# A layer with RWKV mixing, causal and cross attention, and feed-forward

A Trainium2 kernel in raw Bass, and a series of changes to it. Each change is traced through the code, then its result is given.

Weights arrive by DMA as units in the three slots of `raw`, and each unit is taken as two halves. The scalar engine's `split_hi` and the vector engine's `split_lo` turn half `s` into a rounded part and a rest in slot `s % NSPLIT` of `w_hi` and `w_lo`, and the tensor engine multiplies with three matmuls per step. Halves are counted on `hi_done` and `lo_done`; `load_unit` waits for both counts before it refills a slot of `raw`, and `quarter` on the tensor engine waits for them before it reads a half. These dense quarters fill gaps between the steps of the recurrent mixer and the attention heads, whose buffers `s0` to `s4`, `AR`, `X` and `U` pass between engines under semaphores. Gpsimd builds the masks and constants, loads the gate weights and sums some squares.

## The inputs

The reference program's inputs, by name, type and shape:

~~~text
x: float32 [1, 256, 1024]
mem: float32 [1, 256, 1024]
norm_mix: float32 [1, 1024]
w_in: float32 [1, 1024, 3328]
rwkv_mu: float32 [1, 1792]
rwkv_w0: float32 [1, 512]
rwkv_w_up: float32 [1, 64, 512]
rwkv_a0: float32 [1, 512]
rwkv_a_up: float32 [1, 64, 512]
rwkv_g_up: float32 [1, 128, 512]
rwkv_k_k: float32 [1, 512]
rwkv_k_a: float32 [1, 512]
rwkv_r_k: float32 [1, 8, 64]
rwkv_ln_w: float32 [1, 512]
rwkv_ln_b: float32 [1, 512]
w_mix_out: float32 [1, 1024, 1024]
norm_xattn: float32 [1, 1024]
norm_mem: float32 [1, 1024]
w_xq: float32 [1, 1024, 1024]
w_xkv: float32 [1, 1024, 2048]
w_xo: float32 [1, 1024, 1024]
norm_ffn: float32 [1, 1024]
w_ff1: float32 [1, 1024, 4096]
w_ff2: float32 [1, 4096, 1024]
norm_final: float32 [1024]
~~~

## The kernel

This version passes the check below. Parts that the changes do not touch are left out, as marked.

~~~python
import math
from contextlib import ExitStack
import concourse.bass as bass
from concourse import mybir
D, T, M = 1024, 256, 256
KT = D // 128
RW, NH, HD = 512, 8, 64
NP = RW // 128
CH, BLK = 32, 16
NCH = T // CH
NG = 4
DECAY = math.exp(-0.5)
GN_EPS, NORM_EPS = 64e-5, 1e-6
XH, XD = 4, 256
NF = 8
NT = T // 128
NRAW, NSPLIT = 3, 3
NEG = -1e30
PARAMS = [("norm_mix", 8), ("norm_mem", 8), ("norm_xattn", 8), ("norm_ffn", 8), ("norm_final", 8),
          ("rwkv_mu", 14), ("rwkv_w0", 4), ("rwkv_a0", 4), ("rwkv_k_k", 4), ("rwkv_k_a", 4),
          ("rwkv_r_k", 4), ("rwkv_ln_w", 4), ("rwkv_ln_b", 4)]
ROW = {}
for _n, _c in PARAMS:
    ROW[_n] = sum(c for _, c in ROW.values()), _c
NROW = sum(c for _, c in PARAMS)
# ... lines 26 to 42 left out
UNITS = units()
OUTS = []
# ... lines 45 to 47 left out
OUT_OF_HALF = {_s: _o for _o, _x in enumerate(OUTS) for _s in range(_x[1], _x[2] + 1)}
FIRST = {_x[3]: _o for _o, _x in reversed(list(enumerate(OUTS)))}
KIND = {_x[3]: [_o for _o, _y in enumerate(OUTS) if _y[3] == _x[3]] for _x in OUTS}
LAST = {_x[3]: _o for _o, _x in enumerate(OUTS)}
QUARTERS = []
# ... lines 53 to 56 left out
                     ((0, 0), (2, 0), (0, 1), (1, 0), (1, 1), (2, 1), (3, 0), (3, 1))]
    elif UNITS[_u][0] in ("mv", "xv"):
        QUARTERS += [(2 * _u + _i, _p) for _p in range(2) for _i in range(2)]
    elif _u == len(UNITS) - 1:
        QUARTERS += [(2 * _u + _i, _p) for _p in range(2) for _i in range(2)]
    elif UNITS[_u][4] != 1 or _late is None:
        QUARTERS += [(2 * _u + _i, _p) for _i in range(2) for _p in range(2)]
BEGUN, DONE = {}, {}
for _q, (_s, _) in enumerate(QUARTERS):
    BEGUN.setdefault(_s, _q)
    DONE[_s] = _q
ENDS = {DONE[_x[2]]: _o for _o, _x in enumerate(OUTS)}
AFTER = {_q + 1: _o for _q, _o in ENDS.items()}
def nth(o):
    return sum(x[3] == OUTS[o][3] for x in OUTS[:o])
FILL_START = 3
FILL_EARLY = 3, 2, 1, 1, 4, 1, 1, 0, 0, 1, 0, 2, 1, 2, 3, 3, 3, 2
FILL_GROUP = ((1, 1, 0, 1, 1, 1, 0, 1, 1, 1),
              (2, 1, 1, 1, 1, 1, 2, 1, 1, 1),
              (0, 0, 0, 1, 1, 1, 0, 0, 0, 0),
              (3, 0, 0, 1, 0, 1, 1, 0, 0, 1))
FILL_PHI = 1, 1
FILL_STATE = 0, 1, 2, 1, 1, 2, 1
FILL_END = 2, 1, 1, 0, 0
FILL_MIX = 1, 0, 1, 0
FILL_CROSS = (1, 3, 0, 1), (2, 1, 1, 1), (1, 2, 1, 1), (0, 1, 1, 1), (1, 1, 0, 0)
def in_order(do):
    step = [0]
    def moba():
        i, part = divmod(step[0], 3)
        step[0] += 1
# ... lines 88 to 162 left out
PHASE = {_x[3]: 2 * (_x[2] + 1) for _x in OUTS}
# ... lines 164 to 190 left out
def build(nc, io, out):
    f32, f32r = mybir.dt.float32, mybir.dt.float32r
    ALU, ACT, AX = mybir.AluOpType, mybir.ActivationFunctionType, mybir.AxisListType
    ctx = ExitStack()
    with ctx:
        def sb(name, shape, dt=f32):
            return ctx.enter_context(nc.sbuf_tensor(name, shape, dt))
        def sem(name):
            return ctx.enter_context(nc.semaphore(name))
        def flat(x):
            return x.rearrange("p a t -> p (a t)")
        def by_token(x):
            return flat(x).rearrange("p (n c) -> p n c", n=NT)
# ... lines 204 to 224 left out
        AR = sb("AR", [128, NP, NT, 2, 128])
        btok = sb("btok", [128, NT, RW])
        U = sb("U", [128, 2 * NH, 128])
        X = sb("X", [128, 4, 512])
# ... lines 229 to 248 left out
        PHI = flat(X[:, :, :])[:, 0:6 * 256].rearrange("p (c h k) -> p c h k", c=6, h=NP)
# ... lines 250 to 253 left out
        gate_up = AR[:, 0, :, :, :].rearrange("p n a t -> p (n a t)")
        xqT = zT[:, 0:8, :]
        sq_out = neu[:, :, :, :].rearrange("p a b c -> p (a b c)")[:, 0:D]
        diagonal = [x.rearrange("p (n c) -> p n c", n=NT) for x in (prob[:, 1, :], probT[:, 0, :])]
        square, square_sum = s1[:, 0:2, :], s2[:, 0:2, :]
        h_tok, ostage = xval, by_token(xkey[:, :, :])
        gain_out, hid_sq = flat(s0[:, :, :]), flat(s3[:, :, :]).rearrange("p (n c) -> p n c", n=2)
        fin = sb("fin", [128, 10])
        r_sq, sq_sum, first_sum, root = fin[:, 0:2], fin[:, 2:6], fin[:, 6:8], fin[:, 8:10]
        bank = [ctx.enter_context(nc.psum_tensor(f"bank{i}", [128, 512], f32)) for i in range(8)]
        B, dense_bank = bank[0:6], bank[6:8]
        out_acc = [[bank[2 * n + j] for j in range(2)] for n in range(NT)]
        raw_in = [sem(f"raw_in{i}") for i in range(NRAW)]
        x_in, mem_in, mix_in = [sem("x_in0"), sem("x_in1")], sem("mem_in"), sem("mix_in")
        act_sums, act_root, dve_diag, pe_spread_rms = sem("act_sums"), sem("act_root"), sem("dve_diag"), sem("pe_spread_rms")
        dve_copy, act_rest, act_factor, dve_tails, dve_R = (
            sem(n) for n in ("dve_copy", "act_rest", "act_factor", "dve_tails", "dve_R"))
        params_in, lora_in, gate_in, out_done = sem("params_in"), sem("lora_in"), sem("gate_in"), sem("out_done")
        hi_done, lo_done, dense_mm, out_taken = sem("hi_done"), sem("lo_done"), sem("dense_mm"), sem("out_taken")
        pool_const, pool_link, act_link, dve_link = sem("pool_const"), sem("pool_link"), sem("act_link"), sem("dve_link")
        pe_params, dve_params = sem("pe_params"), sem("dve_params")
        pe_load, act_op, dve_op = sem("pe_load"), sem("act_op"), sem("dve_op")
        pe_square, pool_square = sem("pe_square"), sem("pool_square")
        act_rms, dve_rms = sem("act_rms"), sem("dve_rms")
        act_hidden, dve_hidden = sem("act_hidden"), sem("dve_hidden")
        dve_shift, act_gates, pe_lora, act_lora = sem("dve_shift"), sem("act_gates"), sem("pe_lora"), sem("act_lora")
        dve_sums, act_exp = sem("dve_sums"), sem("act_exp")
        act_kk, pe_kk, dve_kk, act_kkroot, dve_kkinv = sem("act_kk"), sem("pe_kk"), sem("dve_kk"), sem("act_kkroot"), sem("dve_kkinv")
        pe_spread, dve_kk_all, dve_A, dve_B = sem("pe_spread"), sem("dve_kk_all"), sem("dve_A"), sem("dve_B")
        dve_keys, dve_reads = sem("dve_keys"), sem("dve_reads")
        pe_bonus, dve_bonus = sem("pe_bonus"), sem("dve_bonus")
        pe_btok, act_btok, dve_ktok, pe_vtok, act_vtok = sem("pe_btok"), sem("act_btok"), sem("dve_ktok"), sem("pe_vtok"), sem("act_vtok")
        pe_mats, dve_mats, pe_nmat, dve_nmat = sem("pe_mats"), sem("dve_mats"), sem("pe_nmat"), sem("dve_nmat")
        pe_pow2, act_pow2, dve_pow2 = sem("pe_pow2"), sem("act_pow2"), sem("dve_pow2")
# ... lines 288 to 307 left out
        def gain(name, k):
            return par[:, ROW[name][0] + k:ROW[name][0] + k + 1]
        def pair(x):
            return x.rearrange("p (a t) -> p a t", a=2)
        def quad(x):
            return x.rearrange("p (a t) -> p a t", a=4)
        def rows(h):
            return slice(HD * (h % 2), HD * (h % 2) + HD)
        def cols(h):
            return slice(HD * h, HD * h + HD)
        def unit_of(g, j):
            return g // 2, 4 * (g % 2) + j
        def tokens_of(n):
            return slice(128 * n, 128 * n + 128)
        def split_views(s):
            u, i = divmod(s, 2)
            k = 8
            r = raw[:, u % NRAW, :].rearrange("p (k c) -> p k c", k=8)[:, :, 128 * i:128 * i + 128]
            if UNITS[u][0] == "f2":
                k, r = 2, raw[:, u % NRAW, :].rearrange("p (k c) -> p k c", k=4)[:, 2 * i:2 * i + 2, :]
            if UNITS[u][0] in ("mv", "xv"):
                k, r = 4, raw[:, u % NRAW, :].rearrange("p (k c) -> p k c", k=8)[:, 4 * i:4 * i + 4, :]
            return r, lambda w: w[:, s % NSPLIT, :].rearrange("p (k c) -> p k c", k=k)
        def head_no(who, h):
            return h if who == "m" else NH + h
        def reach(who, n):
            return 128 if who == "m" and n == 0 else 256
        def op_no(what, j):
            return {"x": 0, "mem": 4, "mix": 8, "xo": 12}[what] + j
        def load_bank(m, q):
            return B[q] if m == 0 else B[4 + q % 2]
        block = ctx.enter_context(nc.Block())
        @block.sync
        def _(sp):
            sp.dma_start(prow[0:8, :], io["norm_mix"].rearrange("l (r p) -> (l r) p", p=128)).then_inc(mix_in, 16)
            x = io["x"].rearrange("b (n p) d -> p (b n) d", p=128)
            for half in range(2):
                c = slice(512 * half, 512 * half + 512)
                sp.dma_start(stage[0][:, :, c], x[:, :, c]).then_inc(x_in[half], 16)
            def load_unit(u):
                what, src, r, c, _ = UNITS[u]
                if u >= NRAW:
                    sp.wait_ge(hi_done, 2 * (u - NRAW) + 2)
                    sp.wait_ge(lo_done, 2 * (u - NRAW) + 2)
                w = io[src].rearrange("l (k p) n -> p (l k) n", p=128)
                k, n = (4, 512) if what == "f2" else (8, 256)
                sp.dma_start(raw[:, u % NRAW, :].rearrange("p (k c) -> p k c", k=k),
                             w[:, r:r + k, c:c + n]).then_inc(raw_in[u % NRAW], 16)
            load_unit(0)
            for name, (r, c) in ROW.items():
                if name != "norm_mix":
                    v = io[name]
                    v = v.rearrange("l h d -> (l h d)") if len(v.shape) == 3 else \
                        v.rearrange("l d -> (l d)") if len(v.shape) == 2 else v
                    sp.dma_start(prow[r:r + c, :], v.rearrange("(r p) -> r p", p=128)).then_inc(params_in, 16)
            sp.dma_start(lora_up[0:64, :], io["rwkv_w_up"].rearrange("l r c -> (l r) c")).then_inc(lora_in, 16)
            sp.dma_start(lora_up[64:128, :], io["rwkv_a_up"].rearrange("l r c -> (l r) c")).then_inc(lora_in, 16)
            sp.dma_start(stage[1], io["mem"].rearrange("b (n p) d -> p (b n) d", p=128)).then_inc(mem_in, 16)
            for u in range(1, len(UNITS)):
                load_unit(u)
                if u == len(UNITS) - 8:
                    sp.wait_ge(dve_gate, 4)
                    sp.dma_start(gain_out, io["norm_final"].unsqueeze(0).to_broadcast([128, D])).then_inc(gain_in, 16)
            o = out.rearrange("b (n p) d -> p (b n) d", p=128)
            for n in range(NT):
                for j, done in enumerate((act_final, dve_final)):
                    c = slice(512 * j, 512 * j + 512)
                    sp.wait_ge(done, n + 1)
                    sp.dma_start(o[:, n, c], ostage[:, n, c]).then_inc(out_done, 16)
            sp.wait_ge(out_done, 64)
        @block.gpsimd
        def _(pool):
            n = [0]
            def link(ins):
                n[0] += 1
                ins.then_inc(pool_link, 1)
                pool.wait_ge(pool_link, n[0])
            def select(ap, pattern, base, cm, op=ALU.is_ge, fill=0.0):
                link(nc.gpsimd.affine_select(out=ap, in_=ap, compare_op=op, fill=fill, base=base,
                                             pattern=pattern, channel_multiplier=cm))
            link(nc.gpsimd.memset(ident[:, :], 0.0))
            select(ident[:, :], [[-1, 128]], 0, 1, ALU.not_equal, 1.0)
            nc.gpsimd.memset(eps[:, 0:1], NORM_EPS)
            nc.gpsimd.memset(ones[:, :], 1.0 / D).then_inc(pool_const, 1)
            for t, v in ((hblock, 1.0 / HD), (maskX, 1.0), (mask_d, 1.0), (mask_n, 1.0), (ind, 1.0), (indT, 1.0),
                         (causal, 0.0)):
# ... lines 394 to 401 left out
            select(ind[:, :, :], [[-128, NP], [HD, 8]], HD - 1, -1)
            it = indT[:, :, :].rearrange("j n (b k) -> j n b k", b=2)
            select(it, [[-2, NP], [-1, 2], [0, HD]], 0, 1, ALU.is_equal)
            for part in range(4):
                m = maskX[:, part, :]
                select(m, [[1, 128]], 0 if part % 2 else -1, -1)
                select(m.rearrange("p (c r) -> p c r", r=CH), [[-CH, 128 // CH], [0, CH]], 0, 1)
            for m, sign in ((mask_d, -1), (mask_n, 1)):
                select(m[:, :], [[-sign, 128]], -1, sign)
                mb = m[:, :].rearrange("p (c r) -> p c r", r=BLK)
                select(mb, [[-BLK, 128 // BLK], [0, BLK]], 0, 1)
                select(mb, [[BLK, 128 // BLK], [0, BLK]], BLK - 1, -1)
            link(nc.gpsimd.tensor_tensor(maskX[:, 0, :], maskX[:, 0, :], mask_d[:, :], ALU.subtract))
            nc.gpsimd.affine_select(out=causal[:, :, :], in_=causal[:, :, :], compare_op=ALU.is_ge, fill=NEG, base=0,
                                    pattern=[[128, NT], [-1, 256]], channel_multiplier=1).then_inc(pool_const, 1)
            pool.wait_ge(dve_q, NG)
            pool.dma_start(gate_up, io["rwkv_g_up"].rearrange("l r c -> (l r) c")).then_inc(gate_in, 16)
            for count, what in enumerate(("mix", "xo")):
                for j in range(4):
                    pool.wait_ge(out_taken, FIRST[what] + j + 1)
                    if j == 0 and count:
                        pool.wait_ge(pe_square, 1)
                    h = hT[:, 2 * j:2 * j + 2, :]
                    if j == 0:
                        link(nc.gpsimd.tensor_tensor(square_sum, h, h, ALU.mult))
                        continue
                    link(nc.gpsimd.tensor_tensor(square, h, h, ALU.mult))
                    last = nc.gpsimd.tensor_tensor(square_sum, square_sum, square, ALU.add)
                    if j < 3:
                        link(last)
                last.then_inc(pool_square, 1)
        @block.tensor
        def _(pe):
            mm, turn_op = nc.tensor.matmul, nc.tensor.transpose
            pe.wait_ge(pool_const, 1)
            at = [0]
            def quarter(q):
                s, part = QUARTERS[q]
                what, _, r, _, _ = UNITS[s // 2]
                if q == BEGUN[s]:
                    o = OUT_OF_HALF.get(s, 0)
                    if what != "f2" and s == OUTS[o][1] and o >= 2:
                        pe.wait_ge(out_taken, o - 1)
                    pe.wait_ge(hi_done, s + 1)
                    pe.wait_ge(lo_done, s + 1)
                _, view = split_views(s)
                wh, wl = view(w_hi), view(w_lo)
                if what == "f2":
                    down(q, s, part, wh, wl)
                    return
                o = OUT_OF_HALF[s]
                which = 1 if what in ("xk", "xv", "xo") else 0
                opening = o - FIRST[what] <= (what in ("xo", "f1")) and s == OUTS[o][1]
                if what == "mix" and q == BEGUN[s] and s == OUTS[FIRST[what]][1]:
                    pe.wait_ge(dve_values, NH)
                b = dense_bank[o % 2]
                if what in ("mv", "xv"):
                    dst = b[:, 256 * part:256 * part + 256]
                    for k in range(4):
                        xk = 4 * (s % 2) + k
                        hi, lo = op_hi[which][:, xk, tokens_of(part)], op_lo[which][:, xk, tokens_of(part)]
                        mm(dst, hi, wh[:, k, :], start=(xk == 0), stop=False)
                        mm(dst, hi, wl[:, k, :], start=False, stop=False)
                        last = mm(dst, lo, wh[:, k, :], start=False, stop=(xk == KT - 1))
                    if q == DONE[s]:
                        last.then_inc(dense_mm, 1)
                    return
                dst = b[:, (s % 2) * T:(s % 2) * T + T]
                for k in range(4 * part, 4 * part + 4):
                    first, final = q == BEGUN[s] and k % 4 == 0, q == DONE[s] and k % 4 == 3
                    if what == "mix" and s == OUTS[FIRST[what]][1] and k in (0, 2):
                        pe.wait_ge(dve_gate, 3 + k // 2)
                    if opening and what == "xo" and k % 2 == 0:
                        pe.wait_ge(dve_values, NH + k // 2 + 1)
                    if opening and what in ("z", "xk", "xq", "f1") and k % 2 == 0:
                        pe.wait_ge(dve_op, op_no({"z": "x", "xk": "mem", "xq": "mix", "f1": "xo"}[what], k // 2) + 1)
                    mm(dst, wh[:, k, :], op_hi[which][:, k, :], start=first, stop=False)
                    mm(dst, wh[:, k, :], op_lo[which][:, k, :], start=False, stop=False)
                    last = mm(dst, wl[:, k, :], op_hi[which][:, k, :], start=False, stop=final)
                if q == DONE[s]:
                    last.then_inc(dense_mm, 1)
            def down(q, s, n, wh, wl):
                _, _, r, _, j = UNITS[s // 2]
# ... lines 485 to 497 left out
                elif q == DONE[s]:
                    last.then_inc(dense_mm, 1)
            def dense(n):
                for q in range(at[0], at[0] + n):
                    quarter(q)
                at[0] += n
            bank5 = [None]
            def residual(i):
                n, j = divmod(i, 2)
                if i == 0:
                    pe.wait_ge(out_taken, LAST["xo"] + 1)
                    pe.wait_ge(dve_rms, 4)
                if i >= 2:
# ... lines 511 to 514 left out
            def params(part):
# ... lines 516 to 518 left out
                else:
                    pe.wait_ge(params_in, 16 * (len(PARAMS) - 1))
                    pe.wait_ge(dve_params, 1)
                    turn_op(B[4][:, 0:NROW], prow[0:NROW, :], ident[0:NROW, 0:NROW]).then_inc(pe_params, 1)
# ... lines 523 to 571 left out
            def head_sums(src, signal):
                for p in range(NP):
                    last = mm(B[0][0:8, 0:T], ind[:, p, :], src[:, p, :], start=(p == 0), stop=(p == NP - 1))
                last.then_inc(signal, 1)
            def by_pair(banks, lhs, rhs, signal):
                for p in range(NP):
                    last = mm(B[banks[p // 2]][:, (p % 2) * T:(p % 2) * T + T], lhs(p), rhs(p), start=True, stop=True)
                last.then_inc(signal, 1)
            def key_sums():
                pe.wait_ge(pool_const, 2)
                pe.wait_ge(act_kk, 1)
                pe.wait_ge(act_lora, 1)
                head_sums(s4, pe_kk)
            def keys(step):
                if step:
                    return
                pe.wait_ge(dve_kkinv, 1)
                by_pair((1, 2), lambda p: indT[:, p, :], lambda p: hsum[:, :], pe_spread)
            def tokens():
                pe.wait_ge(dve_tails, 1)
                pe.wait_ge(dve_kk_all, 1)
                for src, b in ((s0, 0), (s1, 2)):
                    for n in range(NT):
                        for p in range(NP):
                            last = turn_op(B[b + n][:, tokens_of(p)], src[:, p, tokens_of(n)], ident[:, :])
                last.then_inc(pe_btok, 1)
            def bonus():
                pe.wait_ge(dve_shift, 7)
                pe.wait_ge(act_btok, 1)
                pe.wait_ge(dve_ktok, 1)
                for n in range(NT):
                    for p in range(NP):
                        last = turn_op(B[1 + n][:, tokens_of(p)], zT[:, 8 + p, tokens_of(n)], ident[:, :])
                last.then_inc(pe_vtok, 1)
                pe.wait_ge(dve_reads, 1)
# ... lines 607 to 627 left out
            def four(b, lhs, rhs):
                for j in range(4):
                    last = mm(B[b][:, tokens_of(j)], neu[:, lhs, j, :], neu[:, rhs, j, :], start=True, stop=True)
                return last
            def pow2(g):
                pe.wait_ge(dve_nmat, g + 1)
                four(2, 1, 0)
                four(3, 0, 1).then_inc(pe_pow2, 1)
# ... lines 636 to 641 left out
            def pow8(g):
                pe.wait_ge(act_pow4, g + 1)
                pe.wait_ge(dve_pow4, g + 1)
                four(3, 0, 1)
                four(0, 1, 4).then_inc(pe_pow8, 1)
# ... lines 647 to 657 left out
            def solve(g):
                pe.wait_ge(act_sides, g + 1)
                pe.wait_ge(dve_inverse, g + 1)
                four(3, 4, 3).then_inc(pe_solve, 1)
            def carry(g):
                pe.wait_ge(act_solve, g + 1)
                for j in range(4):
                    last = mm(B[0][:, tokens_of(j)], X[:, j, 0:128], neu[:, 0, j, :], start=True, stop=True)
                last.then_inc(pe_carry, 1)
            def solved(g):
                pe.wait_ge(act_carry, g + 1)
                four(1, 4, 1).then_inc(pe_solved, 1)
# ... lines 670 to 716 left out
            def states_out():
                pe.wait_ge(dve_state, NCH - 2)
                for h in range(NH):
                    for c in range(1, NCH):
# ... lines 721 to 724 left out
            def center():
                pe.wait_ge(dve_states_out, 1)
                by_pair((2, 3), lambda p: hblock[:, :], lambda p: s0[:, p, :], pe_mean)
            def deviation():
                pe.wait_ge(act_dev, 1)
                head_sums(s1, pe_var)
            def normalize():
                pe.wait_ge(dve_std, 1)
                by_pair((1, 2), lambda p: indT[:, p, :], lambda p: hsum[:, :], pe_norm)
            def gate():
                pe.wait_ge(gate_in, 16)
                by_pair((0, 3), lambda p: gate_up[:, tokens_of(p)], lambda p: zT[:, 13, :], pe_gate)
            def scores(who, h):
                if who == "x":
                    pe.wait_ge(out_taken, FIRST["xq"] + h + 1)
                elif h == 0:
                    pe.wait_ge(out_taken, FIRST["mq"] + 4)
                no = head_no(who, h)
                if no:
# ... lines 744 to 792 left out
        def _(act):
# ... lines 794 to 797 left out
            def link(ins):
                links[0] += 1
                ins.then_inc(act_link, 1)
                act.wait_ge(act_link, links[0])
# ... lines 802 to 808 left out
            def quarter(q):
                if q % 2 == 0 and q // 2 + 2 < 2 * len(UNITS):
                    split_hi(q // 2 + 2)
                if q in AFTER:
                    follow(AFTER[q])
                if q in ENDS and OUTS[ENDS[q]][3] == "f1":
                    take(ENDS[q])
            def follow(o):
                what, j = OUTS[o][3:5]
                if what == "z":
                    act.wait_ge(dve_params, 2)
                    act.wait_ge(out_taken, o + 1)
                    for a in range(2):
                        t = 2 * j + a
                        last = op(zT[:, t, :], tmp[:, 0, a * T:a * T + T], ACT.Copy, scale=onemu[:, t:t + 1])
                    last.then_inc(act_rest, 1)
                if what == "xo":
                    operand(what, j)
                if what == "f1":
                    hidden(o)
            def dense(n):
                for q in range(at[0], at[0] + n):
                    quarter(q)
                at[0] += n
# ... lines 833 to 840 left out
            def hidden(o):
                n = nth(o)
                act.wait_ge(out_taken, o + 1)
                k = 4 * (n // 2 % 2) + 2 * (n % 2)
                op(op_hi[1][:, k:k + 2, :], pair(tmp[:, n % 2, :]), ACT.Square).then_inc(act_hidden, 1)
# ... lines 846 to 851 left out
            def load(m, q):
                n = 4 * m + q
                if m == 0:
                    act.wait_ge(dve_copy, q + 1)
                    if q == 0:
                        act.wait_ge(dve_params, 1)
# ... lines 858 to 881 left out
            def rms(i):
# ... lines 883 to 885 left out
                act.wait_ge(pe_square, i - 1)
                act.wait_ge(out_taken, FIRST["mix"] + 4)
                op(rinv[:, 0, :], B[5][:, 0:T], ACT.Sqrt, bias=eps[:, 0:1]).then_inc(act_rms, 1)
            def gates():
                act.wait_ge(dve_shift, 1)
                op(zT[:, 13, :], zT[:, 13, :], ACT.Sigmoid)
                op(zT[0:64, 12, :], zT[0:64, 12, :], ACT.Tanh).then_inc(act_gates, 1)
            def rates():
                act.wait_ge(pe_lora, 1)
# ... lines 895 to 899 left out
            def decays():
                act.wait_ge(dve_sums, 1)
                op(s2[:, :, :], s1[:, :, :], ACT.Exp, scale=-DECAY)
                op(s0[:, :, :], s0[:, :, :], ACT.Exp, scale=-DECAY)
                op(s1[:, :, :], s1[:, :, :], ACT.Exp, scale=DECAY).then_inc(act_exp, 1)
            def key_sums():
                act.wait_ge(dve_shift, 3)
                for p in range(NP):
                    last = op(s4[:, p, :], zT[:, 4 + p, :], ACT.Square, scale=gain("rwkv_k_k", p))
                last.then_inc(act_kk, 1)
            def key_norm():
                act.wait_ge(dve_kk, 1)
                op(hsum[:, :], hsum[:, :], ACT.Sqrt).then_inc(act_kkroot, 1)
            def keys(step):
                if step == 2:
                    act.wait_ge(dve_A, 1)
                    for p in range(NP):
                        last = op(s0[:, p, :], s3[:, p, :], ACT.Identity, scale=gain("rwkv_k_a", p), bias=one_k_a[:, p:p + 1])
                    last.then_inc(act_factor, 1)
            def tokens():
                act.wait_ge(pe_btok, 1)
                op(btok[:, 0, :], B[0][:, :], ACT.Copy)
                op(btok[:, 1, :], B[1][:, :], ACT.Copy).then_inc(act_btok, 1)
# ... lines 923 to 927 left out
            def pow2(g):
                act.wait_ge(pe_pow2, g + 1)
                op(neu[:, 2, :, :], quad(B[2][:, :]), ACT.Copy).then_inc(act_pow2, 1)
            def pow4(g):
                act.wait_ge(pe_pow4, g + 1)
                op(neu[:, 0, :, :], quad(B[0][:, :]), ACT.Copy)
                op(neu[:, 1, :, :], quad(B[1][:, :]), ACT.Copy).then_inc(act_pow4, 1)
            def pow8(g):
                act.wait_ge(pe_pow8, g + 1)
                op(neu[:, 2, :, :], quad(B[3][:, :]), ACT.Copy).then_inc(act_pow8, 1)
            def sides(g):
                act.wait_ge(pe_sides, g + 1)
                op(neu[:, 3, :, :], quad(B[2][:, :]), ACT.Copy).then_inc(act_sides, 1)
            def solve(g):
                act.wait_ge(pe_solve, g + 1)
                op(neu[:, 0, :, :], quad(B[3][:, :]), ACT.Copy).then_inc(act_solve, 1)
            def carry(g):
                act.wait_ge(pe_carry, g + 1)
                op(neu[:, 1, :, :], quad(B[0][:, :]), ACT.Copy).then_inc(act_carry, 1)
            def outq(g):
                act.wait_ge(pe_outq, g + 1)
                n, p = g // 2, 2 * (g % 2)
                op(s0[:, p:p + 2, tokens_of(n)], pair(B[2][:, 0:256]), ACT.Copy).then_inc(act_out, 1)
            def phi(half):
                if half == 0:
# ... lines 953 to 959 left out
            def deviation():
                act.wait_ge(dve_center, 1)
                op(s1[:, :, :], s0[:, :, :], ACT.Square).then_inc(act_dev, 1)
                act.wait_ge(pe_var, 1)
                op(hsum[:, :], B[0][0:8, 0:T], ACT.Sqrt, scale=1.0 / HD, bias=eps[0:8, 1:2]).then_inc(act_std, 1)
            def gate():
                for b in range(2):
                    act.wait_ge(dve_gate, b + 1)
                    op(op_hi[0][:, 2 * b:2 * b + 2, :], s0[:, 2 * b:2 * b + 2, :], ACT.Copy).then_inc(act_gate, 1)
            def scores(who, h):
                act.wait_ge(dve_scores, head_no(who, h) + 1)
# ... lines 971 to 975 left out
            def turn(who, h):
                act.wait_ge(pe_turn, head_no(who, h) + 1)
                n = 384 if who == "m" else 512
                op(flat(probT[:, :, :])[:, 0:n], B[5][:, 0:n], ACT.Copy).then_inc(act_turn, 1)
# ... lines 980 to 986 left out
            def residual(i):
                n, j = divmod(i, 2)
                act.wait_ge(pe_resid, i + 1)
                op(h_tok[:, n, 512 * j:512 * j + 512], B[4 + j][:, :], ACT.Copy).then_inc(act_resid, 1)
# ... lines 991 to 1012 left out
        @block.vector
        def _(dve):
            tt, ts, stt, cp = (nc.vector.tensor_tensor, nc.vector.tensor_scalar,
                               nc.vector.scalar_tensor_tensor, nc.vector.tensor_copy)
            dve.wait_ge(pool_const, 1)
            at, links = [0], [0]
            def link(ins):
                links[0] += 1
                ins.then_inc(dve_link, 1)
                dve.wait_ge(dve_link, links[0])
            def split_lo(s):
                dve.wait_ge(hi_done, s + 1)
                r, view = split_views(s)
                tt(view(w_lo), r, view(w_hi).bitcast(f32), ALU.subtract).then_inc(lo_done, 1)
            def quarter(q):
                if q % 2 == 0 and q // 2 + 2 < 2 * len(UNITS):
                    split_lo(q // 2 + 2)
                if q in AFTER and q not in ENDS:
                    follow(AFTER[q])
                if q in ENDS:
                    if OUTS[ENDS[q]][3] != "f1":
                        take(ENDS[q], *OUTS[ENDS[q]][3:5])
            def follow(o):
                what, j = OUTS[o][3:5]
                if what == "z":
                    shift(nth(o), j)
                if what == "xo":
                    operand(what, j)
                if what == "f1":
                    hidden(nth(o))
            def dense(n):
                for q in range(at[0], at[0] + n):
                    quarter(q)
                at[0] += n
            def take(o, what, j):
                dve.wait_ge(dense_mm, OUTS[o][2] + 1)
                src = pair(dense_bank[o % 2][:, :])
                if what in ("mix", "xo"):
                    h = hT[:, 2 * j:2 * j + 2, :]
                    if what == "xo":
                        dve.wait_ge(pool_square, 1)
                    dve.wait_ge(out_taken, o)
                    tt(h, src, h, ALU.add).then_inc(out_taken, 1)
                    return
                n = nth(o)
                if what == "z" and n:
                    dve.wait_ge(dve_shift, n)
                if what in ("mv", "xv"):
                    values_of, m = (mval, 0) if what == "mv" else (xval, 1)
                    for n in range(NT):
                        last = ts(values_of[:, n, 256 * j:256 * j + 256], dense_bank[o % 2][:, 256 * n:256 * n + 256],
                                  row_sum[:, 2 * m + n:2 * m + n + 1], None, ALU.mult)
                    last.then_inc(out_taken, 1)
                    return
                if what in ("z", "xk", "xv"):
                    dve.wait_ge(dve_rms, 2 if what in ("xk", "xv") else 1)
                if o == FIRST["xq"]:
                    dve.wait_ge(dve_rms, 3)
# ... lines 1071 to 1073 left out
                r = 1 if what in ("xk", "xv") else 0
                tt(dst, src, rinv[:, r:r + 1, :].to_broadcast([128, 2, T]), ALU.mult).then_inc(out_taken, 1)
            def shift(n, j):
                dve.wait_ge(act_rest, n + 1)
                for a in range(2):
                    t = 2 * j + a
                    last = stt(out=zT[:, t, 1:T], in0=tmp[:, 0, a * T:a * T + T - 1], scalar=gain("rwkv_mu", t),
                               in1=zT[:, t, 1:T], op0=ALU.mult, op1=ALU.add)
                last.then_inc(dve_shift, 1)
            def operand(what, j):
                dve.wait_ge(act_op, op_no(what, j) + 1)
# ... lines 1085 to 1090 left out
            def hidden(n):
                dve.wait_ge(out_taken, FIRST["f1"] + n + 1)
                sq = hid_sq[:, n % 2, :]
                link(tt(sq, tmp[:, n % 2, :], tmp[:, n % 2, :], ALU.mult))
                dve.wait_ge(act_hidden, n + 1)
                k = 4 * (n // 2 % 2) + 2 * (n % 2)
                tt(op_lo[1][:, k:k + 2, :], pair(sq), op_hi[1][:, k:k + 2, :].bitcast(f32),
                   ALU.subtract).then_inc(dve_hidden, 1)
            def params(part):
                dve.wait_ge(pe_params, part + 1)
# ... lines 1101 to 1109 left out
            def load(m, q):
                if m == 0:
                    for c in ((0, 1), (2,), (3,), ())[q]:
                        dve.wait_ge(pe_load, c + 1)
                        cp(hT[:, 2 * c:2 * c + 2, :], pair(B[c][:, :])).then_inc(dve_copy, 1)
                    dve.wait_ge(dve_copy, q + 1)
                    dve.wait_ge(dve_params, 1)
                elif q == 0:
# ... lines 1118 to 1134 left out
            def spread(m):
                dve.wait_ge(pe_spread_rms, m + 1)
                cp(rinv[:, m, :], B[5][:, 0:T]).then_inc(dve_rms, 1)
# ... lines 1138 to 1145 left out
            def sums():
                dve.wait_ge(act_lora, 1)
                dve.wait_ge(pool_const, 2)
                link(nc.vector.tensor_tensor_scan(out=flat(s1[:, :, :]), data0=reset, data1=flat(s0[:, :, :]),
                                                  initial=0.0, op0=ALU.mult, op1=ALU.add))
                tt(s0[:, :, :], s1[:, :, :], s0[:, :, :], ALU.subtract).then_inc(dve_sums, 1)
            def key_norm():
                dve.wait_ge(pe_kk, 1)
# ... lines 1154 to 1156 left out
            def keys(step):
# ... lines 1158 to 1165 left out
                if step == 1:
                    dve.wait_ge(dve_kk_all, 1)
                    dve.wait_ge(act_exp, 1)
                    cp(pend[:, :, :], s2[:, :, CH - 1::CH])
                    stt(out=AR[:, :, :, 0, :].rearrange("p a n t -> p (a n) t"), in0=q(s4), scalar=-1.0,
                        in1=q(s0), op0=ALU.mult, op1=ALU.mult).then_inc(dve_A, 1)
                if step == 2:
                    dve.wait_ge(act_factor, 1)
                    link(tt(rate, kk, rate, ALU.mult))
                    tt(rate, rate, p_inv, ALU.mult).then_inc(dve_B, 1)
                if step == 3:
                    dve.wait_ge(dve_B, 1)
                    link(tt(kz, flat(s0[:, :, :]), kz, ALU.mult))
                    tt(kk, kz, p_inv, ALU.mult).then_inc(dve_keys, 1)
            def reads():
                dve.wait_ge(dve_shift, 5)
                q = lambda x: x.rearrange("p a (n t) -> p (a n) t", n=NT)
                tt(AR[:, :, :, 1, :].rearrange("p a n t -> p (a n) t"), q(zT[:, 0:4, :]), q(s2[:, :, :]), ALU.mult)\
                    .then_inc(dve_R, 1)
                dve.wait_ge(dve_keys, 1)
                at_end = pend[:, :, :].rearrange("p a c -> p (a c)").unsqueeze(2).to_broadcast([128, NP * NCH, CH])
                chunks = lambda x: x[:, :, :].rearrange("p a (c t) -> p (a c) t", t=CH)
                tt(chunks(s0), chunks(s3), at_end, ALU.mult)
                tt(chunks(s1), chunks(s4), at_end, ALU.mult).then_inc(dve_tails, 1)
                dve.wait_ge(dve_R, 1)
                for p in range(NP):
                    last = stt(out=s2[:, p, :], in0=zT[:, p, :], scalar=gain("rwkv_r_k", p), in1=zT[:, 4 + p, :],
                               op0=ALU.mult, op1=ALU.mult)
                last.then_inc(dve_reads, 1)
            def bonus():
                dve.wait_ge(pe_bonus, 1)
                for a, b in ((0, 3), (2, 0)):
                    last = stt(out=s2[:, a:a + 2, :], in0=pair(B[b][:, :]), scalar=float(HD), in1=zT[:, 8 + a:10 + a, :],
                               op0=ALU.mult, op1=ALU.mult)
                last.then_inc(dve_bonus, 1)
            def tokens():
                dve.wait_ge(pe_btok, 1)
                dve.wait_ge(dve_reads, 1)
                cp(ktok[:, 0, :], B[2][:, :])
                cp(ktok[:, 1, :], B[3][:, :]).then_inc(dve_ktok, 1)
# ... lines 1206 to 1220 left out
            def pow2(g):
                dve.wait_ge(pe_pow2, g + 1)
                cp(neu[:, 3, :, :], quad(B[3][:, :])).then_inc(dve_pow2, 1)
            def pow4(g):
                dve.wait_ge(pe_pow4, g + 1)
                tt(neu[:, 4, :, :], quad(B[2][:, :]), neu[:, 4, :, :], ALU.add).then_inc(dve_pow4, 1)
            def pow8(g):
                dve.wait_ge(pe_pow8, g + 1)
                tt(neu[:, 4, :, :], quad(B[0][:, :]), neu[:, 4, :, :], ALU.add).then_inc(dve_pow8, 1)
            def sides(g):
                dve.wait_ge(pe_sides, g + 1)
                tt(neu[:, 4, :, :], quad(B[1][:, :]), neu[:, 4, :, :], ALU.add).then_inc(dve_inverse, 1)
            def solved(g):
                dve.wait_ge(pe_solved, g + 1)
                tt(U[:, 4 * g:4 * g + 4, :], quad(B[1][:, :]), neu[:, 0, :, :], ALU.add).then_inc(dve_solved, 1)
            def outq(g):
                dve.wait_ge(pe_outq, g + 1)
                n, p = g // 2, 2 * (g % 2)
                tt(s1[:, p:p + 2, tokens_of(n)], pair(B[3][:, 0:256]), AR[:, p:p + 2, n, 1, :], ALU.add).then_inc(dve_q, 1)
            def phi(half):
                if half == 0:
                    for p in range(NP):
                        ts(s2[:, p, :], s2[:, p, :], gain("rwkv_ln_b", p), None, ALU.add).then_inc(dve_ln_b, 1)
            def from_bank(b):
                return B[b][:, 0:256].rearrange("p (h v) -> p h v", h=NP)
            def psi(c):
# ... lines 1247 to 1254 left out
                else:
                    tt(s4[:, :, 0:HD], from_bank(3 - c % 2), s4[:, :, 0:HD], ALU.add).then_inc(dve_psi, 1)
            def state(c):
                dve.wait_ge(dve_psi, c + 1)
                dve.wait_ge(pe_state, c)
                tt(states[:, c, :, :], from_bank(c % 2), s4[:, :, 0:HD], ALU.add).then_inc(dve_state, 1)
            def states_out():
                dve.wait_ge(pe_states_out, 1)
# ... lines 1263 to 1273 left out
            def deviation():
                dve.wait_ge(act_std, 1)
                nc.vector.reciprocal(hsum[:, :], hsum[:, :]).then_inc(dve_std, 1)
            def normalize():
# ... lines 1278 to 1282 left out
                link(last)
                tt(s0[:, :, :], s0[:, :, :], s2[:, :, :], ALU.add).then_inc(dve_norm, 1)
            def gate():
                dve.wait_ge(dve_norm, 1)
# ... lines 1287 to 1290 left out
                for b in range(2):
                    dve.wait_ge(act_gate, b + 1)
                    tt(op_lo[0][:, 2 * b:2 * b + 2, :], s0[:, 2 * b:2 * b + 2, :],
                       op_hi[0][:, 2 * b:2 * b + 2, :].bitcast(f32), ALU.subtract).then_inc(dve_gate, 1)
            def scores(who, h):
                no = head_no(who, h)
# ... lines 1297 to 1318 left out
            def values(who, h):
                dve.wait_ge(act_values, head_no(who, h) + 1)
                if who == "m":
                    r, k = rows(h), 4 + h // 2
                    tt(op_lo[0][r, k, :], B[4][r, 0:T], op_hi[0][r, k, :].bitcast(f32), ALU.subtract).then_inc(dve_values, 1)
                else:
                    k = slice(2 * h, 2 * h + 2)
# ... lines 1326 to 1354 left out
INPUTS = ["x", "mem", "norm_mix", "w_in", "rwkv_mu", "rwkv_w0", "rwkv_w_up", "rwkv_a0", "rwkv_a_up", "rwkv_g_up",
          "rwkv_k_k", "rwkv_k_a", "rwkv_r_k", "rwkv_ln_w", "rwkv_ln_b", "w_mix_out", "norm_xattn", "norm_mem",
          "w_xq", "w_xkv", "w_xo", "norm_ffn", "w_ff1", "w_ff2", "norm_final"]
def kernel(**inputs):
# ... lines 1359 to 1363 left out
    for name in INPUTS:
        a = np.ascontiguousarray(inputs[name])
        arrays[f"in_{name}"] = a
        io[name] = nc.dram_tensor(f"in_{name}", a.shape, mybir.dt.from_np(a.dtype), kind="ExternalInput").ap()
    out = nc.dram_tensor("out", (1, T, D), mybir.dt.float32, kind="ExternalOutput").ap()
# ... lines 1369 to 1371 left out
~~~

## The check

Each version is built for the chip and then run in the instruction-level simulator with its race detector on. The run must end, and the outputs must be finite and agree with the reference within bounds. A version can fail by a data race (a PSUM bank conflict among them), a semaphore race, a deadlock, NaN or inf, wrong values, a read of memory that it has not written, or a refusal by the build. The simulator fills memory that was never written with NaN and refuses most reads of bytes that still belong to an earlier tile.

## Change 1, to the kernel above

~~~diff
--- before.py
+++ after.py
@@ -266,8 +266,7 @@
         raw_in = [sem(f"raw_in{i}") for i in range(NRAW)]
         x_in, mem_in, mix_in = [sem("x_in0"), sem("x_in1")], sem("mem_in"), sem("mix_in")
         act_sums, act_root, dve_diag, pe_spread_rms = sem("act_sums"), sem("act_root"), sem("dve_diag"), sem("pe_spread_rms")
-        dve_copy, act_rest, act_factor, dve_tails, dve_R = (
-            sem(n) for n in ("dve_copy", "act_rest", "act_factor", "dve_tails", "dve_R"))
+        dve_copy, act_rest, act_factor, dve_tails = sem("dve_copy"), sem("act_rest"), sem("act_factor"), sem("dve_tails")
         params_in, lora_in, gate_in, out_done = sem("params_in"), sem("lora_in"), sem("gate_in"), sem("out_done")
         hi_done, lo_done, dense_mm, out_taken = sem("hi_done"), sem("lo_done"), sem("dense_mm"), sem("out_taken")
         pool_const, pool_link, act_link, dve_link = sem("pool_const"), sem("pool_link"), sem("act_link"), sem("dve_link")
@@ -1180,14 +1179,12 @@
             def reads():
                 dve.wait_ge(dve_shift, 5)
                 q = lambda x: x.rearrange("p a (n t) -> p (a n) t", n=NT)
-                tt(AR[:, :, :, 1, :].rearrange("p a n t -> p (a n) t"), q(zT[:, 0:4, :]), q(s2[:, :, :]), ALU.mult)\
-                    .then_inc(dve_R, 1)
+                tt(AR[:, :, :, 1, :].rearrange("p a n t -> p (a n) t"), q(zT[:, 0:4, :]), q(s2[:, :, :]), ALU.mult)
                 dve.wait_ge(dve_keys, 1)
                 at_end = pend[:, :, :].rearrange("p a c -> p (a c)").unsqueeze(2).to_broadcast([128, NP * NCH, CH])
                 chunks = lambda x: x[:, :, :].rearrange("p a (c t) -> p (a c) t", t=CH)
                 tt(chunks(s0), chunks(s3), at_end, ALU.mult)
                 tt(chunks(s1), chunks(s4), at_end, ALU.mult).then_inc(dve_tails, 1)
-                dve.wait_ge(dve_R, 1)
                 for p in range(NP):
                     last = stt(out=s2[:, p, :], in0=zT[:, p, :], scalar=gain("rwkv_r_k", p), in1=zT[:, 4 + p, :],
                                op0=ALU.mult, op1=ALU.mult)
~~~

The change removes the semaphore `dve_R`, so in `reads` the product into `AR` signals nothing and the `stt` loop into `s2` no longer waits for it. Two things are to be checked: whether the product has finished reading `s2` before the `stt` loop overwrites it, and whether the increment of `dve_reads` still tells the tensor engine that the product's part of `AR` is written.

The first `tt` of `reads` reads all of `s2` and writes `AR[:, :, :, 1, :]`, now with no increment. Behind it come `dve.wait_ge(dve_keys, 1)`, two products into `s0` and `s1`, and four `stt` that write `s2[:, p, :]`. The vector engine raises `dve_keys` itself, in `keys`, so that increment lies in front of `reads` and covers nothing in it. `dve_tails` is raised behind the product, but the vector engine does not wait for it. The overwrite of `s2` therefore has no semaphore behind the read of `s2`, which is a data race.

The Trainium skill's VectorE page says that the drain between ops is no data-visibility fence. The staleness it measured was gone with one intervening op, and two products intervene here; what is broken is the semaphore order that the detector demands.

`dve_reads` is raised by the last `stt`, which stands behind the `AR` product in VectorE's strict FIFO queue, so the tensor engine's wait in `bonus` still covers that write. The version fails on `s2`.

Verdict: it fails with a data race.

Result: the version failed with a data race.

~~~text
RaceCondition: Single-core race (core 0)
WRITE(s2) without proper synchronization with prior op READ(s2) which is DVE instruction #72, but this WRITE is only synchronized with DVE instructions through #68.
Prior Instruction I-5419 : DVE TensorTensor wait:S[dve_shift]>=5 out=[dt.float32@AR_set+128:[[2048, 128], [256, 8], [1, 128]]] in=[dt.float32@zT_set:[[3584, 128], [1, 1024]], dt.float32@s2_set:[[1024, 128], [1, 1024]]] op=AluOpType.mult 
[cut]
~~~

## Change 2, to the kernel above

~~~diff
--- before.py
+++ after.py
@@ -69,6 +69,10 @@
 AFTER = {_q + 1: _o for _q, _o in ENDS.items()}
 def nth(o):
     return sum(x[3] == OUTS[o][3] for x in OUTS[:o])
+POOL_SPLITS = [*range(3, 12, 2), *range(21, 2 * OUTS[FIRST["mix"]][0], 2)]
+def rests(s):
+    pool = sum(x <= s for x in POOL_SPLITS)
+    return s + 1 - pool, pool
 FILL_START = 3
 FILL_EARLY = 3, 2, 1, 1, 4, 1, 1, 0, 0, 1, 0, 2, 1, 2, 3, 3, 3, 2
 FILL_GROUP = ((1, 1, 0, 1, 1, 1, 0, 1, 1, 1),
@@ -266,10 +270,9 @@
         raw_in = [sem(f"raw_in{i}") for i in range(NRAW)]
         x_in, mem_in, mix_in = [sem("x_in0"), sem("x_in1")], sem("mem_in"), sem("mix_in")
         act_sums, act_root, dve_diag, pe_spread_rms = sem("act_sums"), sem("act_root"), sem("dve_diag"), sem("pe_spread_rms")
-        dve_copy, act_rest, act_factor, dve_tails, dve_R = (
-            sem(n) for n in ("dve_copy", "act_rest", "act_factor", "dve_tails", "dve_R"))
+        dve_copy, act_rest, act_factor, pool_tails, pool_R = sem("dve_copy"), sem("act_rest"), sem("act_factor"), sem("pool_tails"), sem("pool_R")
         params_in, lora_in, gate_in, out_done = sem("params_in"), sem("lora_in"), sem("gate_in"), sem("out_done")
-        hi_done, lo_done, dense_mm, out_taken = sem("hi_done"), sem("lo_done"), sem("dense_mm"), sem("out_taken")
+        hi_done, lo_done, pool_lo, dense_mm, out_taken = sem("hi_done"), sem("lo_done"), sem("pool_lo"), sem("dense_mm"), sem("out_taken")
         pool_const, pool_link, act_link, dve_link = sem("pool_const"), sem("pool_link"), sem("act_link"), sem("dve_link")
         pe_params, dve_params = sem("pe_params"), sem("dve_params")
         pe_load, act_op, dve_op = sem("pe_load"), sem("act_op"), sem("dve_op")
@@ -348,7 +351,10 @@
                 what, src, r, c, _ = UNITS[u]
                 if u >= NRAW:
                     sp.wait_ge(hi_done, 2 * (u - NRAW) + 2)
-                    sp.wait_ge(lo_done, 2 * (u - NRAW) + 2)
+                    by_dve, by_pool = rests(2 * (u - NRAW) + 1)
+                    sp.wait_ge(lo_done, by_dve)
+                    if by_pool:
+                        sp.wait_ge(pool_lo, by_pool)
                 w = io[src].rearrange("l (k p) n -> p (l k) n", p=128)
                 k, n = (4, 512) if what == "f2" else (8, 256)
                 sp.dma_start(raw[:, u % NRAW, :].rearrange("p (k c) -> p k c", k=k),
@@ -414,6 +420,26 @@
             link(nc.gpsimd.tensor_tensor(maskX[:, 0, :], maskX[:, 0, :], mask_d[:, :], ALU.subtract))
             nc.gpsimd.affine_select(out=causal[:, :, :], in_=causal[:, :, :], compare_op=ALU.is_ge, fill=NEG, base=0,
                                     pattern=[[128, NT], [-1, 256]], channel_multiplier=1).then_inc(pool_const, 1)
+            def split_lo(s):
+                pool.wait_ge(hi_done, s + 1)
+                r, view = split_views(s)
+                nc.gpsimd.tensor_tensor(view(w_lo), r, view(w_hi).bitcast(f32), ALU.subtract).then_inc(pool_lo, 1)
+            for s in POOL_SPLITS[:5]:
+                split_lo(s)
+            pool.wait_ge(dve_A, 1)
+            pool.wait_ge(dve_shift, 5)
+            nc.gpsimd.tensor_tensor(AR[:, :, :, 1, :].rearrange("p a n t -> p (a n) t"),
+                                    zT[:, 0:4, :].rearrange("p a (n t) -> p (a n) t", n=NT),
+                                    s2[:, :, :].rearrange("p a (n t) -> p (a n) t", n=NT), ALU.mult).then_inc(pool_R, 1)
+            pool.wait_ge(dve_keys, 1)
+            at_end = pend[:, :, :].rearrange("p a c -> p (a c)").unsqueeze(2).to_broadcast([128, NP * NCH, CH])
+            nc.gpsimd.tensor_tensor(s0[:, :, :].rearrange("p a (c t) -> p (a c) t", t=CH),
+                                    s3[:, :, :].rearrange("p a (c t) -> p (a c) t", t=CH), at_end, ALU.mult)
+            nc.gpsimd.tensor_tensor(s1[:, :, :].rearrange("p a (c t) -> p (a c) t", t=CH),
+                                    s4[:, :, :].rearrange("p a (c t) -> p (a c) t", t=CH), at_end, ALU.mult)\
+                .then_inc(pool_tails, 1)
+            for s in POOL_SPLITS[5:]:
+                split_lo(s)
             pool.wait_ge(dve_q, NG)
             pool.dma_start(gate_up, io["rwkv_g_up"].rearrange("l r c -> (l r) c")).then_inc(gate_in, 16)
             for count, what in enumerate(("mix", "xo")):
@@ -443,7 +469,11 @@
                     if what != "f2" and s == OUTS[o][1] and o >= 2:
                         pe.wait_ge(out_taken, o - 1)
                     pe.wait_ge(hi_done, s + 1)
-                    pe.wait_ge(lo_done, s + 1)
+                    by_dve, by_pool = rests(s)
+                    if s in POOL_SPLITS:
+                        pe.wait_ge(pool_lo, by_pool)
+                    else:
+                        pe.wait_ge(lo_done, by_dve)
                 _, view = split_views(s)
                 wh, wl = view(w_hi), view(w_lo)
                 if what == "f2":
@@ -588,7 +618,7 @@
                 pe.wait_ge(dve_kkinv, 1)
                 by_pair((1, 2), lambda p: indT[:, p, :], lambda p: hsum[:, :], pe_spread)
             def tokens():
-                pe.wait_ge(dve_tails, 1)
+                pe.wait_ge(pool_tails, 1)
                 pe.wait_ge(dve_kk_all, 1)
                 for src, b in ((s0, 0), (s1, 2)):
                     for n in range(NT):
@@ -1025,7 +1055,7 @@
                 r, view = split_views(s)
                 tt(view(w_lo), r, view(w_hi).bitcast(f32), ALU.subtract).then_inc(lo_done, 1)
             def quarter(q):
-                if q % 2 == 0 and q // 2 + 2 < 2 * len(UNITS):
+                if q % 2 == 0 and q // 2 + 2 < 2 * len(UNITS) and q // 2 + 2 not in POOL_SPLITS:
                     split_lo(q // 2 + 2)
                 if q in AFTER and q not in ENDS:
                     follow(AFTER[q])
@@ -1179,15 +1209,7 @@
                     tt(kk, kz, p_inv, ALU.mult).then_inc(dve_keys, 1)
             def reads():
                 dve.wait_ge(dve_shift, 5)
-                q = lambda x: x.rearrange("p a (n t) -> p (a n) t", n=NT)
-                tt(AR[:, :, :, 1, :].rearrange("p a n t -> p (a n) t"), q(zT[:, 0:4, :]), q(s2[:, :, :]), ALU.mult)\
-                    .then_inc(dve_R, 1)
-                dve.wait_ge(dve_keys, 1)
-                at_end = pend[:, :, :].rearrange("p a c -> p (a c)").unsqueeze(2).to_broadcast([128, NP * NCH, CH])
-                chunks = lambda x: x[:, :, :].rearrange("p a (c t) -> p (a c) t", t=CH)
-                tt(chunks(s0), chunks(s3), at_end, ALU.mult)
-                tt(chunks(s1), chunks(s4), at_end, ALU.mult).then_inc(dve_tails, 1)
-                dve.wait_ge(dve_R, 1)
+                dve.wait_ge(pool_R, 1)
                 for p in range(NP):
                     last = stt(out=s2[:, p, :], in0=zT[:, p, :], scalar=gain("rwkv_r_k", p), in1=zT[:, 4 + p, :],
                                op0=ALU.mult, op1=ALU.mult)
~~~

The change moves the `w_lo` splits of the halves in `POOL_SPLITS`, the product into `AR` and the tails in `s0` and `s1` from the vector engine to gpsimd. Two things are to be checked: whether the `lo_done` and `pool_lo` counts from `rests` cover every half awaited, and whether the waits around the moved products order all accesses to `AR`, `s0`, `s1` and `s2`.

`POOL_SPLITS` starts 3, 5, 7, 9, 11, and the vector engine's `quarter` skips exactly these halves. Its own order is 0, 1, 2, 4, 6. `rests(4)` is (4, 1), and its fourth split is half 4. `rests(3)` is (3, 1), and gpsimd's first split is half 3. Half `s` is thus always the last one its count includes. Gpsimd's `split_lo` starts on the same `hi_done` count as the vector engine's, so a slot of `w_lo` is reused under the same wait as before. `load_unit(4)` refills the slot of halves 2 and 3 and waits for `lo_done` 3 and `pool_lo` 1, which covers both.

Gpsimd's product into `AR` waits for `dve_A`, raised in `keys` behind the wait for `act_exp`, so `s2` is written. The `stt` loop overwrites `s2` behind `pool_R`, and `dve_reads` follows, so its waiters see `AR`. The tails wait for `dve_keys`, raised by the last `tt` of `keys`, behind the reads of `s0` there. `tokens` waits for `pool_tails` on the second tail. By the Trainium skill's GPSIMD page each core finishes its share before starting the next instruction, and completion needs all eight, so `s0` is finished too.

Verdict: it passes the check.

Result: the version passed the check.

## Change 3, on top of change 2

~~~diff
--- before.py
+++ after.py
@@ -351,10 +351,7 @@
                 what, src, r, c, _ = UNITS[u]
                 if u >= NRAW:
                     sp.wait_ge(hi_done, 2 * (u - NRAW) + 2)
-                    by_dve, by_pool = rests(2 * (u - NRAW) + 1)
-                    sp.wait_ge(lo_done, by_dve)
-                    if by_pool:
-                        sp.wait_ge(pool_lo, by_pool)
+                    sp.wait_ge(lo_done, 2 * (u - NRAW) + 2)
                 w = io[src].rearrange("l (k p) n -> p (l k) n", p=128)
                 k, n = (4, 512) if what == "f2" else (8, 256)
                 sp.dma_start(raw[:, u % NRAW, :].rearrange("p (k c) -> p k c", k=k),
@@ -469,11 +466,7 @@
                     if what != "f2" and s == OUTS[o][1] and o >= 2:
                         pe.wait_ge(out_taken, o - 1)
                     pe.wait_ge(hi_done, s + 1)
-                    by_dve, by_pool = rests(s)
-                    if s in POOL_SPLITS:
-                        pe.wait_ge(pool_lo, by_pool)
-                    else:
-                        pe.wait_ge(lo_done, by_dve)
+                    pe.wait_ge(lo_done, s + 1)
                 _, view = split_views(s)
                 wh, wl = view(w_hi), view(w_lo)
                 if what == "f2":
~~~

The change makes `load_unit` and the tensor engine's `quarter` wait for all `w_lo` splits on `lo_done` alone, by half number, and drops their waits on `pool_lo`. Two things are to be checked: whether `lo_done` can reach each awaited count without progress by the engine that waits, and whether gpsimd's `w_lo` writes for `POOL_SPLITS` are ordered before the matmuls that read them.

The vector engine still skips `POOL_SPLITS`, so its increments of `lo_done` come from halves 0, 1, 2, 4, 6, 8. `load_unit(4)` refills slot 4 % 3 = 1 of `raw`, which held unit 1, halves 2 and 3, and waits for `hi_done` 4 and `lo_done` 4. The fourth increment is half 4's. Half 3 is split by gpsimd, which raises only `pool_lo`, and nobody waits for that now. The DMA can overwrite `raw` while gpsimd's `split_lo(3)` reads it, which is a data race.

The count also fails further on. The matmuls of half 5 wait for `lo_done` 6, the increment of half 8, and 8 % 3 = 5 % 3 = 2: the wait ends only once half 5's own slots are refilled.

At the second place, the matmuls of half 3 wait for `lo_done` 4 too, so gpsimd's write of `w_lo` slot 0 is unordered against them. The load is met first: it stands directly behind its waits, while those matmuls follow earlier quarters and read `wl` only in their third `mm`.

Verdict: it fails with a data race.

Result: the version failed with a data race.

~~~text
RaceCondition: Single-core race (core 0)
WRITE(raw) without proper synchronization with prior op READ(raw) which is Pool instruction #41, but this WRITE is only synchronized with Pool instructions through #9. The current op is SDMA packets on HWDGE queue of SP (qSPDynamicHW) engines 0,1,2,3,4,5,6,7,8,9,10,11,12,13,14,15 (#22 on engine 0).
Prior Instruction I-336 :  PL TensorTensor wait:S[hi_done]>=4 out=[dt.float32r@w_lo_set:[[3072, 128], [1, 1024]]] in=[dt.float32@raw_set+2176:[[6144, 128], [256, 8], [1, 128]], dt.float32@w_hi_set:[[3072, 128], [1, 1024]]] op=AluOpType.subtract  update:S[pool_lo]++1
[cut]
~~~

## Change 4, on top of change 2

~~~diff
--- before.py
+++ after.py
@@ -469,11 +469,7 @@
                     if what != "f2" and s == OUTS[o][1] and o >= 2:
                         pe.wait_ge(out_taken, o - 1)
                     pe.wait_ge(hi_done, s + 1)
-                    by_dve, by_pool = rests(s)
-                    if s in POOL_SPLITS:
-                        pe.wait_ge(pool_lo, by_pool)
-                    else:
-                        pe.wait_ge(lo_done, by_dve)
+                    pe.wait_ge(lo_done, s + 1)
                 _, view = split_views(s)
                 wh, wl = view(w_hi), view(w_lo)
                 if what == "f2":
~~~

The change makes the tensor engine's `quarter` wait for `lo_done` at `s + 1` for every half, in place of the counts from `rests`; `load_unit` keeps its waits. Two things are to be checked: whether gpsimd's writes of `w_lo` are ordered before the matmuls that read them, and whether `lo_done` can reach `s + 1` before the matmuls of half `s` have run.

Gpsimd writes half 3 into slot 3 % 3 = 0 of `w_lo` and raises `pool_lo`. The tensor engine's `quarter` now waits for `hi_done` 4 and `lo_done` 4 at half 3. The vector engine skips `POOL_SPLITS`, so the increments of `lo_done` come from halves 0, 1, 2, 4, and the fourth is half 4's. Only `load_unit` still waits for `pool_lo`, from unit 4 on; halves 3 and 4 belong to units 1 and 2, loaded with `u` below `NRAW` and no wait. No chain leads from gpsimd's write to the matmul that takes `wl[:, k, :]`. It can read slot 0 before half 3 is there, which is a data race.

The count fails at the second place too. Half 5 waits for `lo_done` 6, and the sixth split is half 8, whose slot 8 % 3 = 2 is the slot of half 5. The count cannot come before half 5's operands are refilled. The race is met first, since half 3 needs only the fourth increment, and half 4 lies in slot 1.

Verdict: it fails with a data race.

Result: the version failed with a data race.

~~~text
RaceCondition: Single-core race (core 0)
READ(w_lo) without proper synchronization with prior op WRITE(w_lo) which is Pool instruction #41, but this READ is only synchronized with Pool instructions through #9.
Prior Instruction I-397 :  PL TensorTensor wait:S[hi_done]>=4 out=[dt.float32r@w_lo_set:[[3072, 128], [1, 1024]]] in=[dt.float32@raw_set+2176:[[6144, 128], [256, 8], [1, 128]], dt.float32@w_hi_set:[[3072, 128], [1, 1024]]] op=AluOpType.subtract  update:S[pool_lo]++1
Current Instruction I-586 :  PE Matmult out=[dt.float32@bank7_set+256:[[512, 128], [1, 256]]] in=[dt.float32r@op0_hi_set:[[2048, 128], [1, 256]], dt.float32r@w_lo_set:[[3072, 128], [1, 128]]] start_tensor_calc=False stop_tensor_calc=False tile_size=(128, 128) tile_position=(0, 0) 
~~~
